# A change to a kernel

A Trainium2 kernel in Tile. Each change is traced through the code before it is run; then its result is given, and at the end why.

## The inputs

From the reference program:

~~~python
D_MODEL = 2048
BATCH = 1
SEQ = 256
DEPTH = 2
N_EVEN = (DEPTH + 1) // 2
N_ODD = DEPTH // 2
SB_HEADS = 8
SB_HEAD_DIM = 128
SB_WIDTH = SB_HEADS * SB_HEAD_DIM
SB_BLOCK = 128
GLA_HEADS = 8
GLA_DK = 64
GLA_DV = 128
GLA_K_WIDTH = GLA_HEADS * GLA_DK
GLA_V_WIDTH = GLA_HEADS * GLA_DV
GLA_GATE_RANK = 16
GLA_GATE_TAU = 16.0
GLA_CHUNK = 64
IN_SPLITS = [SB_WIDTH, 2 * SB_WIDTH, 3 * SB_WIDTH,
             3 * SB_WIDTH + GLA_K_WIDTH,
             3 * SB_WIDTH + 2 * GLA_K_WIDTH,
             3 * SB_WIDTH + 2 * GLA_K_WIDTH + GLA_V_WIDTH,
             3 * SB_WIDTH + 2 * GLA_K_WIDTH + 2 * GLA_V_WIDTH]
IN_WIDTH = 3 * SB_WIDTH + 2 * GLA_K_WIDTH + 2 * GLA_V_WIDTH + GLA_GATE_RANK
MIX_WIDTH = SB_WIDTH + GLA_V_WIDTH
S5_GROUP = 16
S5_GROUPS = D_MODEL // S5_GROUP
S5_STATE = 64
S5_DT_MIN = 1e-3
S5_DT_MAX = 1e-1
D_FF = ((8 * D_MODEL + 3 * 256 - 1) // (3 * 256)) * 256
NORM_EPS = 1e-6
kernel_name = "hybrid_stickbreak_gla_s5_trunk"
~~~

The reference program's inputs, by name, type and shape:

~~~text
x: float32 [1, 256, 2048]
norm_gains: float32 [2, 4, 2048]
w_in: float32 [1, 2048, 6160]
w_gate_up: float32 [1, 16, 512]
b_gate: float32 [1, 512]
gla_norm_gain: float32 [1, 1024]
w_out: float32 [1, 2048, 2048]
s5_lambda_re: float32 [1, 128, 64]
s5_lambda_im: float32 [1, 128, 64]
s5_log_step: float32 [1, 128]
s5_b_re: float32 [1, 128, 64, 16]
s5_b_im: float32 [1, 128, 64, 16]
s5_c_re: float32 [1, 128, 16, 64]
s5_c_im: float32 [1, 128, 16, 64]
s5_d: float32 [1, 2048]
w_glu: float32 [1, 2048, 4096]
w_ffn_in: float32 [2, 2048, 11264]
w_ffn_out: float32 [2, 5632, 2048]
~~~

## The kernel

This version passes the check below. Parts that the changes do not touch are left out, as marked.

~~~python
from contextlib import ExitStack
import numpy as np
import concourse.bass as bass
import concourse.tile as tile
from concourse import mybir
F32 = mybir.dt.float32
F32R = mybir.dt.float32r
I32 = mybir.dt.int32
AF = mybir.ActivationFunctionType
ALU = mybir.AluOpType
AX = mybir.AxisListType
PSUM = bass.MemoryType.PSUM
DRAM = bass.MemoryType.DRAM
D = 2048
KT = 16
DFF = 5632
EPS = 1e-6
EXPSET = "natural_log_exp_and_others"
def constants():
    i = np.arange(128)
    s, t = i[:, None], i[None, :]
    cols = [s == t, s >= t, s < t, np.ones((128, 128)), s < t]
    cols.append(s < 64)
    cols.append(s >= 64)
    cols.append(s % 16 == np.arange(16)[None, :])
    lev = [(s // (2 * b) == t // (2 * b)) & (s % (2 * b) < b) & (t % (2 * b) >= b) for b in (64, 32, 16, 8, 4, 2, 1)]
    return {"consts": np.concatenate([np.asarray(c, np.float32) for c in cols], axis=1),
            "masks": np.concatenate([np.asarray(c, np.float32) for c in lev], axis=1)}
C_ID, C_TRI, C_SB, C_ONE, C_PAR = 0, 128, 256, 384, 640
C_M16 = C_PAR + 2
C_W = C_M16 + 16
LOG2E = 1.4426950408889634
LN2 = (0.693145751953125, 1.4286068203094172e-06)
HALFPI = (1.5703125, 4.837512969970703125e-4, 7.549789954891882e-8)
MAGIC = 12582912.0
class Eng:
    def __init__(self, real, least, fixed, per):
        self.real, self.least, self.fixed, self.per, self.ns = real, least, fixed, per, 0.0
    def __getattr__(self, name):
        f = getattr(self.real, name)
        def call(*a, **k):
            out = a[0] if a else k.get("out")
            if hasattr(out, "shape") and name != "dma_start":
                self.ns += max(self.least, self.fixed + self.per * float(np.prod(out.shape[1:])))
            return f(*a, **k)
        return call
class Core:
    def __init__(self, nc):
        self.vector = Eng(nc.vector, 120.0, 70.0, 1.05)
        self.scalar = Eng(nc.scalar, 200.0, 200.0, 0.84)
        self.tensor, self.gpsimd, self.sync = nc.tensor, nc.gpsimd, nc.sync
class Stream:
    def __init__(self, nc, pool, raw_bufs, part_bufs):
        self.nc, self.pool = nc, pool
        self.raw_bufs, self.part_bufs = raw_bufs, part_bufs
        self.plan, self.loaded, self.split, self.used = [], [], [], 0
        self.limit, self.loans, self.lent = None, [], 0
        self.extra = []
        self.raw, self.free = set(), 0
    def add(self, w, k0, n0, kts):
        for c in range(0, kts, 4):
            self.plan.append((w, k0 + c * 128, n0))
    def buffer(self, name):
        return self.pool.tile([128, 4, 512], F32, tag="wraw", name=name, bufs=self.raw_bufs)
    def load(self):
        i = len(self.loaded)
        w, k, n = self.plan[i]
        t = self.buffer(f"wraw{i}")
        for c in ((0, 4),) if i else ((0, 2), (2, 4)):
            a, b = c
            self.nc.sync.dma_start(t[:, a:b], w[k + a * 128:k + b * 128, n:n + 512].rearrange("(c p) n -> p c n", p=128))
        self.loaded.append(t)
    def part(self, tag, name, dt=F32R):
        return self.pool.tile([128, 2, 512], dt, tag=tag, name=name, bufs=self.part_bufs)
    def convert(self, to=None):
# ... lines 76 to 80 left out
        if c in self.raw:
            self.split.append((raw, None))
            return
        hi, lo = to or (self.part("whi", f"whi{u}"), self.part("wlo", f"wlo{u}"))
        self.nc.scalar.copy(hi, raw)
        self.nc.vector.tensor_sub(lo, raw, hi.bitcast(F32))
        self.split.append((hi, lo))
        if half:
            self.reload()
    def fill(self, upto):
        upto = min(upto, 2 * len(self.plan))
        while len(self.split) < upto:
            self.convert()
    def fill_extra(self):
        if self.extra and len(self.split) // 2 < len(self.loaded):
            self.convert(self.extra.pop(0))
            return 1
        return 0
    def reload(self):
        end = len(self.plan) if self.limit is None else self.limit
        while True:
            while (self.used if self.free in self.raw else len(self.split)) >= 2 * self.free + 2:
                self.free += 1
            room = self.free + self.raw_bufs
            if len(self.loaded) < min(end, room):
                self.load()
            elif self.loans and len(self.loaded) == end and end + self.lent < room:
                self.loans.pop(0)()
                self.lent += 1
            else:
                break
    def next(self, ahead):
        self.fill(self.used + ahead)
        got, self.split[self.used] = self.split[self.used], None
        self.used += 1
        return got
class Kern:
    def __init__(self, tc, io):
        self.tc, self.nc, self.io = tc, Core(tc.nc), io
        self.bg, self.urgent, self.rest = [], [], []
        self.tail = None
    budget = 500.0
    ahead = 3
    def pump(self):
        v, a = self.nc.vector, self.nc.scalar
        v0, a0 = v.ns, a.ns
        self.step()
        for _ in range(len(self.bg)):
            g = self.bg.pop(0)
            more = True
            while more:
                if v.ns - v0 > self.budget or a.ns - a0 > self.budget:
                    self.bg.insert(0, g)
                    return
# ... lines 135 to 138 left out
            if g is not None:
                self.bg.append(g)
    def step(self):
        self.urgent = [g for g in self.urgent if next(g, self) is not self]
    def products(self, ps, acts, tb, u, part):
        hi, lo = part
        mm = self.nc.tensor.matmul
        if lo is None:
            for kk in range(2):
                k = 2 * u + kk
                mm(ps, lhsT=self.whole[k][:, tb * 128:(tb + 1) * 128], rhs=hi[:, kk, :], start=(k == 0), stop=(k == len(acts) - 1))
            return
        for kk in range(2):
            k = 2 * u + kk
            xh, xl = (a[:, tb * 128:(tb + 1) * 128] for a in acts[k])
            mm(ps, lhsT=xh, rhs=hi[:, kk, :], start=(k == 0), stop=False)
            mm(ps, lhsT=xh, rhs=lo[:, kk, :], start=False, stop=False)
            mm(ps, lhsT=xl, rhs=hi[:, kk, :], start=False, stop=(k == len(acts) - 1))
    def linear(self, blocks, acts, evac, opening=None, mid=None, hooks=None, spare=None):
        nc, ws = self.nc, self.ws
        units = len(acts) // 2
        G = 4
        for bi, nb in enumerate(blocks):
            closing = mid is not None and bi == len(blocks) - 1
            pt = self.plin([128, 2, 512])
            ps = [pt[:, 0, :], self.pbig([128, 512]) if closing else pt[:, 1, :]]
            def mm(tb, uu, part):
                self.products(ps[tb], acts, tb, uu, part)
            given = 0
            if closing and spare:
                ws.extra += spare()
            u = opening(mm) if bi == 0 and opening else 0
            end = units - G if closing else units
            while u < end:
                if bi == 0 and hooks and u in hooks:
                    hooks[u]()
                ws.reload()
                p = ws.next(self.ahead)
                mm(0, u, p)
                mm(1, u, p)
                if bi == 0 and hooks and u + 0.5 in hooks:
                    hooks[u + 0.5]()
                u += 1
                if closing and ws.extra:
                    ws.fill(ws.used + 4 + given)
                    given += ws.fill_extra()
                if u < units:
                    self.pump()
            if closing:
                ws.reload()
                parts = [ws.next(G - j) for j in range(G)]
                nc.scalar.preload_act_table(AF.Sqrt)
                for j in range(G):
                    mm(0, u + j, parts[j])
                if ws.limit is None:
                    ws.fill(ws.used + max(1, given))
                evac(nb, 0, ps[0])
                for j in range(G - 1):
                    mm(1, u + j, parts[j])
                mid()
                mm(1, units - 1, parts[-1])
                self.tail = lambda: evac(nb, 1, ps[1])
            else:
                evac(nb, 0, ps[0])
                evac(nb, 1, ps[1])
                self.pump()
    def pairwise(self, blocks, acts, evac, hooks):
# ... lines 206 to 208 left out
        for c in range(0, units, 2):
            for nb, p in zip(blocks, pt):
# ... lines 211 to 220 left out
                if c + 2 == units:
                    for tb in range(2):
                        evac(nb, tb, p[:, tb, :])
                    self.pump()
    def uid(self):
        self._n = getattr(self, "_n", 0) + 1
        return self._n
    def rstds(self, sums, width=D, between=None):
        nc = self.nc
        vs = [self.pool.tile([128, 4], F32, tag="rs", name=f"rs{self.uid()}", bufs=6) for _ in sums]
        cols = [[v[:, i:i + 1] for i in range(4)] for v in vs]
        for ss, (s, q, r, t) in zip(sums, cols):
            nc.vector.tensor_reduce(s, ss, axis=AX.X, op=ALU.add)
        for s, q, r, t in cols:
            nc.scalar.activation(q, s, AF.Sqrt, scale=1.0 / width, bias=self.eps)
        for s, q, r, t in cols:
            nc.vector.tensor_scalar(t, s, 1.0 / width, EPS, op0=ALU.mult, op1=ALU.add)
        if between:
            between()
        for s, q, r, t in cols:
            nc.vector.reciprocal(r, q)
        for s, q, r, t in cols:
            nc.vector.scalar_tensor_tensor(t, r, t, r, op0=ALU.mult, op1=ALU.mult)
        for s, q, r, t in cols:
            nc.vector.tensor_scalar(t, t, -0.5, 1.5, op0=ALU.mult, op1=ALU.add)
        for s, q, r, t in cols:
            nc.vector.tensor_mul(r, r, t)
        return [r for s, q, r, t in cols]
    def split_to(self, hi, lo, src, scale=None):
        nc = self.nc
        if scale is None:
            nc.scalar.copy(hi, src)
            nc.vector.tensor_sub(lo, src, hi.bitcast(F32))
        else:
            nc.scalar.activation(hi, src, AF.Identity, scale=scale)
            nc.vector.scalar_tensor_tensor(lo, src, scale, hi.bitcast(F32), op0=ALU.mult, op1=ALU.subtract)
    def new_x(self):
        self.xh = self.pool.tile([128, 16, 256], F32R, tag="XH", name=f"xh{self.uid()}")
        self.xl = self.pool.tile([128, 16, 256], F32R, tag="XL", name=f"xl{self.uid()}")
    def gcol(self, layer, n):
        return (layer * 4 + n) * 16
    def turn(self, tb, k4, gcol):
        p = self.pbig([128, 4, 128])
        for j in range(4):
            k = 4 * k4 + j
            self.nc.tensor.transpose(p[:, j, :], self.h[tb][:, k * 128:(k + 1) * 128], self.ident)
        self.turned(p, 4 * k4, slice(tb * 128, (tb + 1) * 128), gcol)
    def turned(self, p, k0, tok, gcol):
        nc = self.nc
        g = [self.gT[:, gcol + k0 + j:gcol + k0 + j + 1] for j in range(4)]
        for j in range(4):
            nc.scalar.activation(self.xh[:, k0 + j, tok], p[:, j, :], AF.Identity, scale=g[j])
        for j in range(4):
            hi = self.xh[:, k0 + j, tok]
            nc.vector.scalar_tensor_tensor(self.xl[:, k0 + j, tok], p[:, j, :], g[j], hi.bitcast(F32), op0=ALU.mult, op1=ALU.subtract)
    def plin(self, shape):
        return self.psum.tile(shape, F32, tag="lin", name=f"lin{self.uid()}", bufs=2)
    def pbig(self, shape):
        return self.psum.tile(shape, F32, tag="big", name=f"big{self.uid()}", bufs=2)
    def post(self, layer, which, final=False, hold=()):
        nc, pool = self.nc, self.pool
        gb = pool.tile([128, D], F32, tag="T8", name=f"gb{self.uid()}", bufs=3)
        nc.gpsimd.dma_start(gb, self.io["norm_gains"][layer, which:which + 1, :].to_broadcast([128, D]))
        yg = [pool.tile([128, D], F32, tag="T8", name=f"yg{self.uid()}", bufs=3) for _ in range(2)]
        ss = [pool.tile([128, 4], F32, tag="ss", name=f"ss{self.uid()}", bufs=4) for _ in range(2)]
        self.hss = [pool.tile([128, 4], F32, tag="hss", name=f"hss{self.uid()}", bufs=4) for _ in range(2)]
        def evac(nb, tb, ps):
            c = slice(nb * 512, (nb + 1) * 512)
            junk = self.junk()
            nc.scalar.activation(junk, ps, AF.Square, accum_out=ss[tb][:, nb:nb + 1])
            nc.vector.tensor_mul(yg[tb][:, c], ps, gb[:, c])
            if nb == 3 and tb == 0:
                close(0)
        def close(tb, r=None, blocks=range(4)):
            if r is None:
                (r,) = self.rstds([ss[tb]])
            def update(nb):
                c = slice(nb * 512, (nb + 1) * 512)
                h, y = self.h[tb][:, c], self.last.get((tb, nb), yg[tb][:, c])
                if final and tb == 0 and nb == 3:
                    nc.scalar.activation(y, y, AF.Identity, scale=r)
                    nc.gpsimd.tensor_add(h, y, h)
                else:
                    nc.vector.scalar_tensor_tensor(h, y, r, h, op0=ALU.mult, op1=ALU.add)
                if final:
                    nc.sync.dma_start(self.io["out"][0, tb * 128:(tb + 1) * 128, c], self.h[tb][:, c])
            for nb in blocks:
                if tb == 0 and nb in hold:
                    self.rest.append(lambda nb=nb: update(nb))
                else:
                    update(nb)
        self.last = {}
        self.close, self.yss = close, ss
        return evac, close, yg, gb, ss
    def junk(self):
        return self.pool.tile([128, 512], F32, tag="junk", name=f"junk{self.uid()}", bufs=1)
    def squares(self, tb, blocks=range(4)):
        for nb in blocks:
            self.nc.scalar.activation(self.junk(), self.h[tb][:, nb * 512:(nb + 1) * 512], AF.Square, accum_out=self.hss[tb][:, nb:nb + 1])
    def plan(self):
        io, ws = self.io, self.ws
        w = io["w_in"][0]
        for n0 in self.IN_ORDER:
            ws.add(w, 0, n0, 16)
        for k in (1024, 1536, 0, 512):
            for nb in range(2):
                ws.add(io["w_out"][0], k, nb * 512, 4)
        for nb in range(2, 4):
            ws.add(io["w_out"][0], 1024, nb * 512, 8)
            ws.add(io["w_out"][0], 0, nb * 512, 8)
        self.plan_ffn(0)
        self.glu_chunk = len(ws.plan)
        ws.raw = set(range(self.glu_chunk, self.glu_chunk + 4))
        for k in range(0, D, 512):
            for n0 in (D, 0):
                ws.add(io["w_glu"][0], k, n0, 4)
        for j in range(1, 4):
            ws.add(io["w_glu"][0], 0, D + j * 512, 16)
            ws.add(io["w_glu"][0], 0, j * 512, 16)
        self.plan_ffn(1)
    PARTS = ((0, 4), (4, 8), (8, 11))
    def plan_ffn(self, layer):
        io, ws = self.io, self.ws
        for a, b in self.PARTS:
            for j in range(a, b):
                ws.add(io["w_ffn_in"][layer], 0, j * 512, 16)
                ws.add(io["w_ffn_in"][layer], 0, DFF + j * 512, 16)
            for nb in range(4):
                ws.add(io["w_ffn_out"][layer], a * 512, nb * 512, (b - a) * 4)
    def ffn(self, layer, final, mid, enter):
        nc, tc = self.nc, self.tc
        with ExitStack() as stack:
            fp = ah = al = None
            rs, at = [None, None], {}
            gcol = self.gcol(layer, 2)
            def opening(mm):
                nonlocal fp, ah, al
                ws = self.ws
                parts = [ws.next(2)]
                self.tail()
                self.turn(0, 1, gcol)
                mm(0, 0, parts[0])
                parts.append(ws.next(2))
                mm(0, 1, parts[1])
                self.close(1, *self.rstds([self.yss[1]], between=lambda: ws.fill(ws.used + 2)))
                for j in (2, 3):
                    parts.append(ws.next(1))
                    mm(0, j, parts[j])
                self.turn(1, 0, gcol)
                self.turn(1, 1, gcol)
                for j in range(4):
                    mm(1, j, parts[j])
                    self.turn(j % 2, 2 + j // 2, gcol)
                    ws.fill(ws.used + (j > 0))
                enter()
                fp = stack.enter_context(tc.tile_pool(name=f"ffn{layer}", bufs=1))
                ah = fp.tile([128, 16, 256], F32R, tag="ah", name=f"ah{layer}")
                al = fp.tile([128, 16, 256], F32R, tag="al", name=f"al{layer}")
                return 4
            def stats():
                rs[:] = self.rstds(self.hss)
            def turn_a(a, k):
                yield
                p = self.pbig([128, 2, 4, 128])
                for tb in range(2):
                    for i in range(4):
                        nc.tensor.transpose(p[:, tb, i, :], a[:, tb, i * 128:(i + 1) * 128], self.ident)
                yield
                hi, lo = (t[:, k:k + 4, :].rearrange("p k (b t) -> p b k t", b=2) for t in (ah, al))
                self.split_to(hi, lo, p)
            for part, (a0, a1) in enumerate(self.PARTS):
                def evac_in(nb, tb, ps, a0=a0):
                    j, w = nb
                    if w == 0:
                        if tb == 0:
                            while self.urgent:
                                self.step()
                            at[0] = fp.tile([128, 2, 512], F32, tag="a", name=f"a{self.uid()}", bufs=1)
                        nc.scalar.activation(at[0][:, tb, :], ps, AF.Silu, scale=rs[tb])
                        return
                    a = at[0][:, tb, :]
                    nc.vector.scalar_tensor_tensor(a, ps, rs[tb], a, op0=ALU.mult, op1=ALU.mult)
                    if tb == 1:
                        self.urgent.append(turn_a(at[0], 4 * (j - a0)))
                self.linear([(j, w) for j in range(a0, a1) for w in range(2)], self.acts_x(), evac_in,
                            opening=opening if part == 0 else None, hooks={4.5: lambda: self.squares(0), 5.5: lambda: self.squares(1), 6.5: stats} if part == 0 else None)
                acts = [(ah[:, k, :], al[:, k, :]) for k in range(4 * (a1 - a0))]
                if part == 2:
                    self.got["in"] = True
                    if layer == 0:
                        self.ws.limit = self.glu_chunk
                if part == 0:
                    evac, close, yg, gb, ss = self.post(layer, 3, final, (2,) if final else ())
                    self.yg = yg
                def evac_out(nb, tb, ps, part=part):
                    y = yg[tb][:, nb * 512:(nb + 1) * 512]
                    if part == 0:
                        nc.scalar.copy(y, ps)
                        return
                    nc.vector.tensor_add(y, ps, y)
                    if part == 2:
                        nc.scalar.activation(self.junk(), y, AF.Square, accum_out=ss[tb][:, nb:nb + 1])
                        while self.rest:
                            self.rest.pop(0)()
                        z = y
                        if nb == 3 and not (final and tb == 0):
                            z = self.last[tb, nb] = ps
                        gain = lambda: nc.vector.tensor_mul(z, y, gb[:, nb * 512:(nb + 1) * 512])
                        if final and nb == 3 and tb == 1:
                            self.rest.append(gain)
                        else:
                            gain()
                        if nb == 3 and tb == 0:
                            close(0)
                self.linear(range(4), acts, evac_out, mid=mid if part == 2 else None)
    def build(self):
        nc, tc, io = self.nc, self.tc, self.io
        with tc.tile_pool(name="main", bufs=1) as pool, \
                tc.tile_pool(name="psum", bufs=2, space=PSUM) as psum, \
                tc.tile_pool(name="dram", bufs=1, space=DRAM) as dram, \
                tc.manual_schedule():
            self.pool, self.psum, self.dram = pool, psum, dram
            self.start()
            self.pools = ExitStack()
            self.layer0()
            def enter():
                self.pools.close()
                self.sp = self.pools.enter_context(tc.tile_pool(name="s5a", bufs=1))
                self.got = {}
                self.budget = 700.0
                self.bg.append(self.s5_prep())
            self.ffn(0, False, lambda: self.squares(0, (0, 1)), enter)
            assert not self.bg
            self.ahead = 3
            self.layer1()
            self.ffn(1, True, lambda: None, self.pools.close)
            self.tail()
            self.close(1, *self.rstds([self.yss[1]], between=self.rest.pop()))
    def start(self):
        nc, io, pool = self.nc, self.io, self.pool
        self.eps = pool.tile([128, 1], F32, name="eps")
        nc.vector.memset(self.eps, EPS)
        self.ws = Stream(nc, pool, 3, 5)
        self.plan()
        self.sel = pool.tile([128, C_W - C_PAR], F32, name="sel")
        ident = self.ident = pool.tile([128, 128], F32, name="ident")
        g = self.junk()[:, 0:128]
        nc.sync.dma_start(ident, io["consts"][:, C_ID:C_ID + 128])
        self.h = [pool.tile([128, D], F32, name=f"h{tb}") for tb in range(2)]
        for nb in range(4):
            for tb in range(2):
                nc.sync.dma_start(self.h[tb][:, nb * 512:(nb + 1) * 512], io["x"][0, tb * 128:(tb + 1) * 128, nb * 512:(nb + 1) * 512])
            if nb == 0:
                nc.sync.dma_start(g, io["norm_gains"].rearrange("l n (k p) -> (l n k) p", p=128))
            if nb < 3:
                self.ws.load()
        nc.sync.dma_start(self.sel, io["consts"][:, C_PAR:])
        self.gT = pool.tile([128, 128], F32, name="gT")
        self.gains = g
        self.new_x()
        self.hss = [pool.tile([128, 4], F32, tag="hss", name=f"hss_{tb}", bufs=4) for tb in range(2)]
    IN_ORDER = (3072, 3584, 4096, 4608, 5120, 5632, 0, 1024, 2048, 512, 1536, 2560)
    def t4(self, shape, what, dt=F32):
        return self.mp.tile(shape, dt, tag="T4", name=f"{what}{self.uid()}", bufs=6)
    def layer0(self):
        nc, tc, pool, io = self.nc, self.tc, self.pool, self.io
        nc.scalar.preload_act_table(AF.Sqrt)
        mp = self.pools.enter_context(tc.tile_pool(name="mix0", bufs=1))
        self.mp = mp
        self.cst = mp.tile([128, C_PAR - C_TRI], F32, name="cst")
        nc.sync.dma_start(self.cst, io["consts"][:, C_TRI:C_PAR])
        self.ones = self.cst[:, C_ONE - C_TRI:C_ONE - C_TRI + 128]
        self.og = mp.tile([128, 2, 8, 256], F32R, name="og")
        self.S = mp.tile([128, 3, 8, 128], F32, tag="S", name="S")
        self.qd = [mp.tile([128, 4, 2, 128], F32, name=f"qd{i}") for i in range(2)]
        for t in self.qd:
            nc.gpsimd.memset(t, 0.0)
        self.os = None
        self.got = {}
        rs, sc = [None, None], [None, None]
        def turn4(k4):
            p = self.pbig([128, 4, 256])
            for j in range(4):
                for tb in range(2):
                    k = 4 * k4 + j
                    nc.tensor.transpose(p[:, j, tb * 128:(tb + 1) * 128], self.h[tb][:, k * 128:(k + 1) * 128], self.ident)
            if k4 == 0:
                q = self.pbig([128, 128])
                nc.tensor.transpose(q, self.gains, self.ident)
                nc.vector.tensor_copy(self.gT, q)
                self.ws.fill(1)
            self.turned(p, 4 * k4, slice(0, 256), 0)
        def stats():
            rs[:] = self.rstds(self.hss)
            for t in range(2):
                s = mp.tile([128, 2], F32, name=f"sc{t}")
                nc.vector.tensor_scalar_mul(s[:, 0:1], rs[t], 64 ** -0.5)
                nc.vector.tensor_scalar_mul(s[:, 1:2], rs[t], 128 ** -0.5)
                sc[t] = s
            nc.scalar.preload_act_table_set(EXPSET)
        def evac(n0, tb, ps):
            scale = rs[tb]
            if n0 in (3072,):
                scale = sc[tb][:, 0:1]
            elif n0 in (0, 512):
                scale = sc[tb][:, 1:2]
            if n0 in (5120, 5632):
                return self.gla_gate(n0, tb, ps, scale)
            if n0 in (4096, 4608):
                dst = self.gv[:, tb, n0 - 4096:n0 - 3584]
            else:
                if tb == 0:
                    self.got["open"] = self.t4([128, 2, 512], f"tok{n0}_")
                dst = self.got["open"][:, tb, :]
            nc.scalar.activation(dst, ps, AF.Identity, scale=scale)
            if tb == 1:
                self.got[n0] = self.got.get("open")
        self.gv = pool.tile([128, 2, 1024], F32, tag="T8", name="gv", bufs=3)
        self.sr = pool.tile([128, 2, 1024], F32, tag="T8", name="sr", bufs=3)
        self.bg += [self.gla(rs), self.gla_levels(), self.sb_group(0), self.sb_group(1)]
        self.linear(self.IN_ORDER, self.acts_x(), evac, hooks={0: lambda: turn4(0), 1: lambda: turn4(1), 3: lambda: turn4(2), 5: lambda: turn4(3),
                                                                   4.5: lambda: self.squares(0), 5.5: lambda: self.squares(1), 6.5: stats})
        evac, close, yg, gb, ss = self.post(0, 1)
        self.run_until("gla")
        while self.os is None:
            self.pump()
        acts = [(o[:, 0, k, :], o[:, 1, k, :]) for o in (self.og, self.os) for k in range(8)]
        self.pairwise(range(2), acts, evac, {8: lambda: self.run_until("sb0"), 12: lambda: self.run_until("sb1")})
        self.ahead = 4
        self.linear(range(2, 4), acts, evac, mid=lambda: self.turn(0, 0, self.gcol(0, 2)),
                    spare=lambda: [[self.t4([128, 2, 512], "hl", F32R) for _ in range(2)] for _ in range(3)])
    def acts_x(self):
        return [(self.xh[:, k, :], self.xl[:, k, :]) for k in range(16)]
    def run_until(self, key):
        while key not in self.got:
            assert self.bg
            self.pump()
    def need(self, *keys):
        while not all(k in self.got for k in keys):
            yield
    def feat(self, src, dst):
        yield
        nc = self.nc
        p = self.pbig([128, 2, 4, 128])
        for tb in range(2):
            for j in range(4):
                nc.tensor.transpose(p[:, tb, j, :], src[:, tb, j * 128:(j + 1) * 128], self.ident)
        yield
        nc.vector.tensor_copy(dst.rearrange("p k (b t) -> p b k t", b=2), p)
    def softplus_neg_abs(self, dst, src):
        nc = self.nc
        nc.scalar.activation(dst, src, AF.Abs)
        nc.scalar.activation(dst, dst, AF.Exp, scale=-1.0)
        nc.scalar.activation(dst, dst, AF.Ln, bias=1.0)
    def gla_gate(self, n0, tb, ps, rs):
        nc = self.nc
        n = n0 - 5120
        if "grow" not in self.got:
            g = self.got["grow"] = self.t4([128, 1024], "grow")
            nc.gpsimd.dma_start(g, self.io["gla_norm_gain"].to_broadcast([128, 1024]))
        x = self.sr[:, tb, n:n + 512]
        nc.scalar.activation(x, ps, AF.Silu, scale=rs)
        nc.vector.tensor_mul(x, x, self.got["grow"][:, n:n + 512])
        if tb == 1:
            nc.scalar.preload_act_table_set(EXPSET)
            self.got[n0] = True
    def gla(self, rs):
# ... lines 588 to 591 left out
        wl = wlg[:, 0:256].rearrange("p (c n) -> p c n", c=16)
        nc.sync.dma_start(wl, io["w_in"][0][:, 6144:6160].rearrange("(c p) n -> p c n", p=128))
        wgu = wlg[0:16, 512:1024]
        nc.sync.dma_start(wgu, io["w_gate_up"][0])
        bg = mp.tile([128, 4], F32, name="bg")
        nc.sync.dma_start(bg, io["b_gate"].rearrange("o (f p) -> p (o f)", p=128))
        self.msk = mp.tile([128, 896], mybir.dt.int8, name="msk")
        mf = self.t4([128, 896], "mf")
        nc.sync.dma_start(mf, io["masks"])
        yield
        nc.scalar.copy(self.msk, mf)
        wp = self.t4([128, 2, 16, 16], "wlr_split", F32R)
        self.split_to(wp[:, 0], wp[:, 1], wl)
        dg = self.t4([128, 2, 128], "dg")
        for tb in range(2):
# ... lines 607 to 616 left out
        for tb in range(2):
# ... lines 618 to 651 left out
        S = [self.S[:, i] for i in range(3)]
        def products(out, la, ra, sa, ta, put):
            p = self.pbig([128, 8, 128])
            for f in range(4):
                for par in range(2):
                    pr = slice(par * 64, par * 64 + 64)
                    nc.tensor.matmul(p[:, 4 * par + f, :], lhsT=la[pr, f, sa:sa + 128], rhs=ra[pr, f, ta:ta + 128], start=True, stop=True)
            yield
            put(out, p)
        d = mp.tile([128, 2, 8], F32, name="qk")
# ... lines 662 to 665 left out
        for tb in range(2):
# ... lines 667 to 677 left out
            def later(x):
                return x.rearrange("p h (n two b) -> p h n two b", two=2, b=b)[:, :, :, 1, :]
# ... lines 680 to 690 left out
        o = pool.tile([128, 2, 1024], F32, tag="T8", name="go", bufs=3)
        oss = mp.tile([128, 16], F32, name="oss")
        for tb in range(2):
# ... lines 694 to 698 left out
            nc.scalar.copy(o[:, tb, :].rearrange("p (h d) -> p h d", h=8), p)
            sq = self.t4([128, 8, 128], "gsq")
            nc.scalar.activation(sq, p, AF.Square)
            yield
            nc.vector.tensor_reduce(oss[:, tb * 8:tb * 8 + 8], sq, axis=AX.X, op=ALU.add)
        self.got["scores"] = True
        yield
        v = mp.tile([128, 4, 16], F32, name="ors")
# ... lines 707 to 718 left out
        for tb in range(2):
# ... lines 720 to 728 left out
            tok = slice(tb * 128, (tb + 1) * 128)
            self.split_to(self.og[:, 0, :, tok], self.og[:, 1, :, tok], p)
        self.got["gla"] = True
    def gla_levels(self):
# ... lines 733 to 749 left out
            def view(t):
                return t.rearrange("p f (n w) -> p (f n) w", w=2 * b)
# ... lines 752 to 770 left out
    def sb_group(self, g):
# ... lines 772 to 783 left out
        W = []
        for pair in range(2):
# ... lines 786 to 810 left out
            nc.vector.scalar_tensor_tensor(z, z, 1.0, mask, op0=ALU.min, op1=ALU.mult)
            W.append(z)
        yield from self.need(2048 + g * 512)
        v = self.got.pop(2048 + g * 512)
        yield from self.need("scores")
        if self.os is None:
            self.os = mp.tile([128, 2, 8, 256], F32R, tag="S", name="os")
# ... lines 818 to 822 left out
        yield
        self.split_to(self.os[:, 0, 4 * g:4 * g + 4, :], self.os[:, 1, 4 * g:4 * g + 4, :], p)
        self.got[f"sb{g}"] = True
    def s5_prep(self):
        nc, sp, io = self.nc, self.sp, self.io
        V, dma = nc.vector, nc.sync.dma_start
        mul, add, sub = ALU.mult, ALU.add, ALU.subtract
        dram = self.dram
        self.win_d = dram.tile([16, 8, 2, 64, 128], F32, name="win_d")
        self.e_d = dram.tile([2, 64, 64, 288], F32, name="e_d")
        self.t_d = dram.tile([16, 8, 128, 128], F32, name="t_d")
        bb_d = dram.tile([2, 64, 64, 64], F32, name="bb_d")
        def st(what):
            return sp.tile([128, 2048], F32, tag="st", name=f"{what}{self.uid()}", bufs=2)
        def pw(shape, what):
            return sp.tile(shape, F32, tag="pw", name=f"{what}{self.uid()}", bufs=4)
# ... lines 839 to 847 left out
        lam = sp.tile([128, 2, 9, 64], F32, tag="lam", name="lam", bufs=1)
# ... lines 849 to 888 left out
        V.tensor_scalar_add(cs, cs, 1.0)
        m, q, cq, sq = sl[16], sl[17], sl[18], sl[19]
        V.tensor_scalar(m, k, 0.25, MAGIC, op0=mul, op1=add)
        V.tensor_scalar_add(m, m, -MAGIC)
# ... lines 893 to 896 left out
        V.tensor_scalar(m, m, -1.0, 2.0, op0=mul, op1=add)
        V.tensor_mul(sq, q, m)
        c1, s1, t = sl[20], sl[21], sl[22]
        V.tensor_mul(c1, cs, cq)
        V.tensor_mul(t, sn, sq)
        yield True
        V.tensor_sub(c1, c1, t)
        V.tensor_mul(s1, sn, cq)
        V.tensor_mul(t, cs, sq)
        V.tensor_add(s1, s1, t)
        L = [[lam[:, ri, mm] for mm in range(9)] for ri in range(2)]
# ... lines 908 to 949 left out
        self.lam8 = sp.tile([128, 4, 64], F32, name="lam8")
        dp = sp.tile([128, 16], F32, name="dp")
# ... lines 952 to 958 left out
        l16 = self.lam16 = sp.tile([128, 4, 64], F32, name="lam16")
# ... lines 960 to 969 left out
        B = st("B").rearrange("g (r h p) -> g r h p", r=2, h=16)
# ... lines 971 to 992 left out
        def flush():
            while late:
                late.pop(0)()
        win_g = self.win_d.rearrange("h j e g x -> (e g) h j x")
        def put(d, p0, o):
            for e in range(2):
                dma(d[e, p0:p0 + o.shape[1]].rearrange("p g x -> g p x"), o[64 * e:64 * e + 64])
        for p0 in range(0, 64, 8):
            flush()
            o = pw([128, 8, 2, 2, 16], "bb")
            for ri in range(2):
                for e in range(2):
                    nc.scalar.activation(o[:, :, ri, e, :], B[:, ri, :, p0:p0 + 8].rearrange("g h p -> g p h"), AF.Identity, scale=self.sel[:, e:e + 1])
            late.append(lambda o=o, p0=p0: put(bb_d, p0, o.rearrange("g p r e h -> g p (r e h)")))
            yield
        flush()
        C = st("C").rearrange("g (r p h) -> g r p h", r=2, p=64)
# ... lines 1010 to 1013 left out
        for p0 in range(0, 64, 2):
# ... lines 1015 to 1027 left out
            V.scalar_tensor_tensor(o1, o1, -1.0, t1, op0=mul, op1=sub)
            late.append(lambda o=o, p0=p0: put(self.e_d, p0, o.rearrange("g p r m h -> g p (r m h)")))
            yield
        flush()
# ... lines 1032 to 1035 left out
        def fetch(k):
            for d, s in ((t[:, 0:1152], self.e_d), (t[:, 1152:1408], bb_d)):
                n = d.shape[1]
                dma(d, s.rearrange("e p g x -> (e p) (g x)")[:, n * k:n * k + n])
        def win():
            late = []
            for h0 in range(0, 16, 4):
                b = [B[:, ri, h0:h0 + 4] for ri in range(2)]
                for j in range(8):
# ... lines 1045 to 1047 left out
                    if j == 7:
                        for ri in range(2):
                            nc.scalar.copy(o[:, :, ri, :], b[ri])
                    else:
                        l = [L[ri][7 - j].unsqueeze(1).to_broadcast([128, 4, 64]) for ri in range(2)]
                        tt = pw([128, 2, 4, 64], "tt")
# ... lines 1054 to 1059 left out
                        V.tensor_add(o[:, :, 1, :], o[:, :, 1, :], tt[:, 1])
                    late.append(lambda o=o, h0=h0, j=j: dma(win_g[:, h0:h0 + 4, 7 - j], o.rearrange("g h r p -> g h (r p)")))
                    yield
            late.pop(0)()
            self.got["win"] = True
        self.bg.append(win())
        nc.gpsimd.memset(kp[:, :, 0:112], 0.0)
        fetch(0)
# ... lines 1068 to 1085 left out
        t = self.pool.tile([128, 2, 2048], F32, tag="XH", name="ring23")
# ... lines 1087 to 1089 left out
        t = self.pool.tile([128, 4, 1024], F32, tag="XL", name="t0")
# ... lines 1091 to 1095 left out
        self.e_load(2, sp.tile([128, 4, 2, 144], F32, tag="lam", name="e2", bufs=1))
        def loan(u):
            self.wt.append(self.s5_load("w", u, self.ws.buffer(f"w{u}").rearrange("p c n -> p (c n)")))
        self.ws.loans += [lambda u=u: loan(u) for u in range(4, 7)]
    def s5_load(self, what, u, t, n=2):
        dma = self.nc.sync.dma_start
        if what == "w":
            t = t.rearrange("p (e g x) -> p e g x", e=2, g=8)
            dma(t, self.win_d.rearrange("h j e g x -> (h j) e g x")[:, :, 8 * u:8 * u + 8])
        else:
            dma(t.rearrange("p k x -> p (k x)"), self.t_d.rearrange("h j g x -> (h j) (g x)")[:, 1024 * u:1024 * (u + n)])
        return t
    def e_load(self, kt, t):
        self.e_at[kt] = t
        self.nc.sync.dma_start(t.rearrange("p q r x -> p (q r x)"), self.e_d.rearrange("e p g x -> (e p) (g x)")[:, 1152 * kt:1152 * kt + 1152])
        self.Et[kt] = [t[:, q] for q in range(4)]
    def e_halves(self, kt, ts):
        self.Et[kt], self.e_at[kt] = [], ts
        for i, t in enumerate(ts):
            self.nc.sync.dma_start(t.rearrange("p q r x -> p (q r x)"), self.e_d.rearrange("e p g x -> (e p) (g x)")[:, 1152 * kt + 576 * i:1152 * kt + 576 * i + 576])
            self.Et[kt] += [t[:, 0], t[:, 1]]
    def layer1(self):
        nc, tc, pool, ws = self.nc, self.tc, self.pool, self.ws
        un, ring, wt = self.yg, self.ring, self.wt
        def normed(tb, nb, r, eng):
            o, i = (t[tb][:, nb * 512:(nb + 1) * 512] for t in (un, self.h))
            if eng is nc.scalar:
                eng.activation(o, i, AF.Identity, scale=r)
            else:
                eng.tensor_scalar_mul(o, i, r)
        self.tail()
# ... lines 1127 to 1138 left out
        for nb, eng in enumerate((nc.vector, nc.scalar, nc.vector, nc.scalar)):
# ... lines 1140 to 1142 left out
        def t8(name):
            return pool.tile([128, 2048], F32, tag="T8", name=name, bufs=3)
        Tt, Et = self.Tt, self.Et
        def load_t(kt, t):
            n = t.shape[1] // 1024
            t = t.rearrange("p (k x) -> p k x", k=n)
            self.s5_load("t", kt, t, n)
            for i in range(n):
                Tt[kt + i] = t[:, i].rearrange("p (g x) -> p g x", g=8)
        def e_slot(t):
            return t[:, 0:1152].rearrange("p (q r x) -> p q r x", q=4, r=2)
        def part(what, i):
            return ws.part(("whi", "wlo")[i % 2], f"{what}{i}_", F32).rearrange("p c n -> p (c n)")
        wt.append(self.s5_load("w", 7, t8("w7")))
        for kt in range(4, 10):
            load_t(kt, part("t", kt))
        s5 = self.pools.enter_context(tc.tile_pool(name="s5b", bufs=1))
        def u4(name, dt=F32):
            return s5.tile([128, 1024], dt, tag="U", name=name, bufs=4)
        U = {}
        X = s5.tile([128, 4224], F32, tag="X", name="X").rearrange("p (c r g) -> p c r g", c=33, r=2)
# ... lines 1164 to 1166 left out
        def scan(hf):
            g = slice(32 * hf, 32 * hf + 32)
            def step(lam, N, P, t):
                nc.vector.tensor_mul(t[1], lam[1], P[..., ::-1, :])
                yield
                nc.vector.tensor_mul(t[0], lam[0], P)
                yield
                nc.vector.tensor_add(N, N, t[1])
                yield
                nc.vector.tensor_add(N, N, t[0])
                yield
            def pairs(c):
                l = [lam8[:, a, :, g].unsqueeze(1).to_broadcast([128, 15, 2, 32]) for a in range(2)]
                t = [u4(f"pt{hf}{c}{i}") if hf or c == 3 else part(f"pt{hf}{c}", i) for i in range(2)]
                t = [x[:, 0:960].rearrange("p (c r g) -> p c r g", r=2, g=32) for x in t]
                return step(l, X[:, c:c + 29:2, :, g], X[:, c - 1:c + 28:2, :, g], t)
            yield from pairs(2)
            lam = [lam16[:, a, :, g] for a in range(2)]
            for c in range(4, 32, 2):
                t = s5.tile([128, 2, 2, 32], F32, tag=f"sc{hf}", name=f"sc{hf}_{c}", bufs=2)
                yield from step(lam, X[:, c, :, g], X[:, c - 2, :, g], [t[:, 0], t[:, 1]])
            yield from pairs(3)
        def steps(sc, n, other=None):
            for _ in range(n):
                for i in range(4):
                    next(sc, None)
                    if other is not None and i > 1:
                        next(other, None)
        def tile_of(G):
            return (self.pbig if G < 2 else self.plin)
        def stage_a(G, tb):
            if tb == 0:
                Vt[G] = tile_of(G)([128, 4, 256])
            p = Vt[G]
            for k in range(4):
                kt = 4 * G + k
                nc.tensor.transpose(p[:, k, tb * 128:(tb + 1) * 128], un[tb][:, kt * 128:(kt + 1) * 128], self.ident)
        def stage_v(G):
            p = Vt[G]
            v = Vt[G] = part("v", G).rearrange("p (k e x) -> p k e x", k=4, e=2)
            for k in range(4):
                dst = v[:, k].rearrange("p e (h j) -> p j (e h)", j=8)
                nc.vector.transpose(dst, p[:, k].rearrange("p (c j) -> p j c", j=8)[:, ::-1])
        def stage_b(G):
            p = tile_of(G)([128, 4, 2, 128])
            for k in range(4):
                for e in range(2):
                    nc.tensor.transpose(p[:, k, e, :], Vt[G][:, k, e, :], self.ident)
            U[G] = u4(f"U{G}").rearrange("p (k e x) -> p k e x", k=4, e=2)
            nc.scalar.copy(U[G], p)
        def stage_x(G):
            p = tile_of(G)([128, 4, 2, 2, 64])
            Xt[G] = part("xt", G).rearrange("p (k r x) -> p k r x", k=4, r=2)
            for k in range(4):
                kt = 4 * G + k
                for e in range(2):
                    for q in range(4):
                        nc.tensor.matmul(p[32 * q:32 * q + 32, k, e], lhsT=U[G][:, k, e, 32 * q:32 * q + 32], rhs=wt[kt // 2][:, e, 4 * (kt % 2) + q, :], start=True, stop=True)
            copy = nc.vector.tensor_copy if G < 2 else nc.scalar.copy
            for k in range(4):
                copy(Xt[G][:, k].rearrange("p r (e s) -> p e r s", e=2), p[:, k])
        def stage_t(G):
            p = tile_of(G)([128, 2, 4, 128])
            for ri in range(2):
                for k in range(4):
                    nc.tensor.transpose(p[:, ri, k, :], Xt[G][:, k, ri, :], self.ident)
            for c0, c1, copy in ((0, 16, nc.scalar.copy), (16, 32, nc.vector.tensor_copy if G < 2 else nc.scalar.copy)):
                for ri in range(2):
                    dst = X[:, 1 + c0:1 + c1, ri, 16 * G:16 * G + 16].rearrange("p c (k q) -> p k q c", q=4)
                    copy(dst, p[:, ri].rearrange("p k (q c) -> p k q c", q=4)[:, :, :, c0:c1])
        def within(G):
            y = Y[G] = (self.plin if G < 2 else self.pbig)([128, 2, 4, 128])
            for k in range(4):
                kt = 4 * G + k
                for e in range(2):
                    for q in range(4):
                        nc.tensor.matmul(y[32 * q:32 * q + 32, e, k], lhsT=U[G][:, k, e, 32 * q:32 * q + 32],
                                         rhs=Tt[kt][:, 2 * q + e, :], start=(k == 0), stop=False, skip_group_check=True)
# ... lines 1245 to 1286 left out
        def out(G):
            for kt in range(4 * G, 4 * G + 4):
                et = Et.pop(kt)
                for ri in range(2):
                    for e in range(2):
                        pr = slice(64 * e, 64 * e + 64)
                        for q in range(4):
                            nc.tensor.matmul(Y[G][32 * q:32 * q + 32, e, kt % 4], lhsT=X[pr, 0:32, ri, 4 * kt + q], rhs=et[q][pr, ri, 16:144],
                                             start=False, stop=(kt % 4 == 3 and ri == 1), skip_group_check=True)
                if kt in (0, 1):
                    self.e_halves(kt + 8, self.e_at[kt])
# ... lines 1298 to 1307 left out
        def high(*Gs):
            for G in Gs:
                for k in (0, 2):
                    nc.scalar.copy(self.xh[:, 4 * G + k:4 * G + k + 2], g[G][:, k:k + 2])
        def low(*Gs):
            for G in Gs:
                for k in (0, 2):
                    s = slice(4 * G + k, 4 * G + k + 2)
                    nc.vector.tensor_sub(self.xl[:, s], g[G][:, k:k + 2], self.xh[:, s].bitcast(F32))
# ... lines 1317 to 1323 left out
        def later(G):
            def f():
                out(G)
                high(G)
                low(G)
            return f
        def first(G):
            def f():
                high(G)
                low(G)
            return f
        self.glu(s5, {6: later(2), 7: later(3), 9: first(0), 11: first(1)})
    def glu(self, s5, hooks):
        nc, ws = self.nc, self.ws
        got = {}
        def evac(nb, tb, ps):
            j, w = nb
            if w == 0:
                if tb == 0:
                    got["s"] = s5.tile([128, 2, 512], F32, tag="U", name=f"gsg{self.uid()}", bufs=4)
                nc.scalar.activation(got["s"][:, tb, :], ps, AF.Sigmoid)
                return
            if "p" not in got:
# ... lines 1347 to 1349 left out
            y = yg[tb][:, c]
            nc.vector.tensor_mul(y, ps, got["s"][:, tb, :])
            nc.scalar.activation(self.junk(), y, AF.Square, accum_out=ss[tb][:, j:j + 1])
            nc.vector.tensor_mul(y, y, gb[:, c])
            if j == 3 and tb == 0:
                close(0)
        def spare():
            t = [self.sp.tile([128, 4, 512], F32R, tag="st", name=f"hl{i}", bufs=2) for i in range(2)]
            t = [x[:, i:i + 2, :] for x in t for i in (0, 2)]
            x = s5.tile([128, 4224], F32R, tag="X", name="hlx")
            t += [x[:, i:i + 1024].rearrange("p (c n) -> p c n", c=2) for i in range(0, 4096, 1024)]
            return list(zip(t[::2], t[1::2]))
# ... lines 1362 to 1365 left out
INPUTS = ("x", "norm_gains", "w_in", "w_gate_up", "b_gate", "gla_norm_gain", "w_out", "s5_lambda_re", "s5_lambda_im",
          "s5_log_step", "s5_b_re", "s5_b_im", "s5_c_re", "s5_c_im", "s5_d", "w_glu", "w_ffn_in", "w_ffn_out")
def host_layout(inputs):
    arrays = {n: np.ascontiguousarray(inputs[n]) for n in INPUTS}
    for n in INPUTS:
        if n.startswith("s5_") and n != "s5_d":
            a = arrays[n][0]
            if a.ndim == 3:
                a = a.swapaxes(1, 2)
            arrays[n] = np.ascontiguousarray(a.reshape((64, 2) + a.shape[1:]).swapaxes(0, 1).reshape((1,) + a.shape))
    arrays.update(constants())
    return arrays
def kernel(**inputs):
    import concourse.bacc as bacc
    from concourse.bass_utils import run_bass_kernel_spmd
    nc = bacc.Bacc("TRN2", target_bir_lowering=False, num_devices=1)
    arrays = host_layout(inputs)
    io = {n: nc.dram_tensor(n, a.shape, mybir.dt.from_np(a.dtype), kind="ExternalInput").ap() for n, a in arrays.items()}
    io["out"] = nc.dram_tensor("out", (1, 256, D), F32, kind="ExternalOutput").ap()
    with tile.TileContext(nc) as tc:
        Kern(tc, io).build()
    return run_bass_kernel_spmd(nc, [arrays], core_ids=[0]).results[0]["out"]
~~~

## The check

Each version is built for the chip and then run in the instruction-level simulator with its race detector on. The run must end, and the outputs must be finite and agree with the reference within bounds. A version can fail by a data race, a semaphore race, a deadlock, NaN or inf, wrong values, a read of memory that it has not written, or a refusal by the build. The simulator fills memory that was never written with NaN and refuses most reads of bytes that still belong to an earlier tile. Tile gives a tile its slot at its first write; tiles of one tag take their slots in the order in which the code first writes them, while other ready work may be reordered; a deadlock over slots is found when the kernel is built.

## Change 1, to the kernel above

~~~diff
--- before.py
+++ after.py
@@ -388,8 +388,25 @@
                 yield
                 hi, lo = (t[:, k:k + 4, :].rearrange("p k (b t) -> p b k t", b=2) for t in (ah, al))
                 self.split_to(hi, lo, p)
+            def move_a(a, k):
+                yield
+                t = fp.tile([128, 4, 4, 2, 32], F32, tag="sq", name=f"sq{self.uid()}", bufs=2)
+                for tb in range(2):
+                    nc.vector.transpose(t[:, :, :, tb, :], a[:, tb, :].rearrange("p (k q c) -> p k q c", q=4, c=32))
+                yield
+                m = fp.tile([128, 4, 4, 2, 32], F32, tag="mv", name=f"mv{self.uid()}", bufs=2)
+                for i in range(4):
+                    for q in range(4):
+                        nc.sync.dma_start(m[32 * q:32 * q + 32, :, i], t[32 * i:32 * i + 32, :, q])
+                    yield
+                yield
+                yield
+                for tb in range(2):
+                    hi, lo = (t[:, k:k + 4, tb * 128:tb * 128 + 128].rearrange("p k (i c) -> p k i c", c=32) for t in (ah, al))
+                    self.split_to(hi, lo, m[:, :, :, tb, :])
+                    yield
             for part, (a0, a1) in enumerate(self.PARTS):
-                def evac_in(nb, tb, ps, a0=a0):
+                def evac_in(nb, tb, ps, a0=a0, a1=a1):
                     j, w = nb
                     if w == 0:
                         if tb == 0:
@@ -401,7 +418,7 @@
                     a = at[0][:, tb, :]
                     nc.vector.scalar_tensor_tensor(a, ps, rs[tb], a, op0=ALU.mult, op1=ALU.mult)
                     if tb == 1:
-                        self.urgent.append(turn_a(at[0], 4 * (j - a0)))
+                        self.urgent.append((move_a if final and j < a1 - 1 else turn_a)(at[0], 4 * (j - a0)))
                 self.linear([(j, w) for j in range(a0, a1) for w in range(2)], self.acts_x(), evac_in,
                             opening=opening if part == 0 else None, hooks={4.5: lambda: self.squares(0), 5.5: lambda: self.squares(1), 6.5: stats} if part == 0 else None)
                 acts = [(ah[:, k, :], al[:, k, :]) for k in range(4 * (a1 - a0))]
~~~

### Trace

1. The diff, hunk by hunk.
   - The new generator `move_a(a, k)` uses two tags in `fp`: "sq" `[128, 4, 4, 2, 32]` F32 and "mv" of the same shape, both bufs=2. It runs two `nc.vector.transpose`, sixteen `nc.sync.dma_start` and two `split_to` into `ah`/`al`. It touches no PSUM.
   - `evac_in` gains the default `a1=a1`.
   - The append picks `move_a` when `final and j < a1 - 1`, else `turn_a`. Layer 0 is unchanged. In layer 1 the parts (0,4), (4,8), (8,11) move j = 0,1,2, then 4,5,6, then 8,9; j = 3, 7, 10 still go through `turn_a`.

2. Is the index arithmetic a full transpose? The requirement, from `turn_a`, is `ah[p, k+kk, tb*128 + tok] = a[tok, tb, kk*128 + p]`. The Trainium skill says the DVE transpose works on independent 32×32 blocks.
   - With token 32i+c' and column kk*128+32q+c, `t[:, :, :, tb, :]` receives t[32i+c, kk, q, tb, c'] = a[32i+c', tb, kk*128+32q+c].
   - The DMA `m[32 * q:32 * q + 32, :, i]` from `t[32 * i:32 * i + 32, :, q]` gives m[32q+c, kk, i, tb, c'] = t[32i+c, kk, q, tb, c'].
   - Check i=0, q=0: diagonal, partitions 0–31. Check i=1, q=2: t partitions 32–63, column block 2, go to m partitions 64–95, index i=1. Check i=3, q=3: partitions 96–127 both sides.
   - The split writes `ah[:, k:k+4, tb*128:tb*128+128]` as `p k (i c) -> p k i c` from `m[:, :, :, tb, :]`. Partition 32q+c is the feature and 32i+c' the token, so the required formula holds.

3. Are all bytes of `t` and `m` written before being read? The transposes for tb=0 and tb=1 cover 2 × 4·4·32 = 1024 elements per partition, which is all of `t`. The DMAs cover four q quadrants by four i planes, each 4·2·32 = 256 elements, so 4 × 256 = 1024 per partition of `m`. No hole remains for NaN to show through.

4. Operand legality.
   - Transpose: input and output are both SBUF F32, `[128, 4, 4, 32]`. The strides of the output are 256, 64, 1, and 4·64 = 256, so the outer two fold into 16 blocks at step 64; the input folds to a contiguous 512. `stage_v` already transposes F32 blocks of width 32 with strided operands of one less dimension. The Trainium skill does not say how many dimensions this instruction accepts, but the pattern is equivalent to `[128, 16, 32]`.
   - DMA: source and destination are both `[32, 4, 2, 32]`. Partitions come from dim 0 alone, inner runs are 64 elements (256 bytes), and the dtype is F32 on both sides, so no cast is asked of the HWDGE queue.
   - Split: `nc.scalar.copy(hi, src)` writes F32R from F32, and `tensor_sub(lo, src, hi.bitcast(F32))` has two SBUF inputs, both starting at partition 0. That satisfies the warning about inputs starting in different quadrants.

5. Do Python names resolve correctly? In `move_a`, `t` is the tile, while `(t[...] for t in (ah, al))` has its own scope. `fp`, `ah`, `al` are bound by `opening` through `nonlocal`, and `evac_in` for j=0, w=1 is reached only after that opening returned 4. The expression `(move_a if final and j < a1 - 1 else turn_a)(...)` binds `a1` per part through the default.

6. Does a move finish before its result is read? The generator yields once first, then after the transposes, then four times in the DMA loop, twice idle and once after each split: ten yields, with the eleventh call returning the sentinel.
   - `step` retains a generator until `next(g, self)` returns `self`.
   - For j=0, the append occurs at w=1, tb=1. The next block is (1, 0), with a `pump` after most of its 16 units, enough to finish it. In any case `while self.urgent: self.step()` drains it at that block's tb=0 evacuation.
   - For j=6, the drain at j=7 precedes every out-projection matmul. For j=9, the drain at j=10 does the same.
   - The last j keeps `turn_a`, whose split arrives at its third step: one pump after evacuation, then pumps after out-projection units 0 and 1, while k = 12..15 are read at u = 6 and 7. In part 2 the last j writes k = 8..11, read at u = 4 and 5; part 2's first out block is not the closing one. That timing is unaltered.

7. Can the single "a" buffer be overwritten while the move still reads it? `at[0] = fp.tile(... tag="a" ... bufs=1)` is created after the drain loop, so the transposes that read the old tile are earlier in code. Its first write, the Silu activation, waits for that release. The DMAs read `t`, not `a`.

8. Slots of "sq" and "mv". One move is live at a time because of the drain. The third move (j=2) takes the slot of j=0, whose DMAs and splits were all emitted before the drain at j=1. Each release depends only on instructions earlier in the written order, so no slot cycle can form.

9. The added DMAs share `nc.sync` with weight loads. Can that close a loop? A move's DMA waits on the vector transposes, which wait on `at[0]`, which waits on matmuls whose weight loads were issued earlier. Later weight loads queue behind, and nothing the move needs is behind it. The sixteen DMAs write disjoint bytes of `m`, and `split_to` reads `m` as a tile, so Tile waits for all of them. HWDGE completion is not FIFO, yet every semaphore here is generated by Tile from tile accesses rather than inferred from queue order.

10. Does writing `ah`/`al` for part 1 collide with matmuls of part 0's out-projection? Those matmuls are emitted earlier, and Tile's tracking orders the scalar and vector writes after them. Within a part, k = 4(j−a0) keeps the moves in disjoint ranges 0–3, 4–7, 8–11, while `turn_a` has 12–15 (8–11 in part 2).

11. Space. New per partition: 2 × 4096 + 2 × 4096 = 16384 bytes. `fp` in layer 1 becomes 16384 + 16384 + 4096 + 16384 = 53248. During layer 0 the same main pool coexists with `mp`, whose printed tiles include og 16384, S/os 16384, qd 8192, T4 24576 and cst 2048, at least 67584. Since `self.pools.close` runs before `fp` opens in `ffn(1, ...)`, 53248 fits where 67584 already did.

12. Could the larger `fp` overlay something of s5a/s5b still to be read? The lent "hl" and "hlx" halves hold split weights running ahead of use. `given` reaches at most four, since four pairs are lent, and `ws.fill(ws.used + max(1, given))` stops at FFN units 0–3. The opening consumes `parts[0]` to `parts[3]` before `enter()`. Their last reads are therefore before the pool closes, and Tile orders the new first writes behind those releases. `glu` is partly left out, but its printed `spare` shows the four pairs.

13. Weighing. The mapping is exact, coverage is full, the drain precedes every consumer, and space has a proven bound. The riskiest new access is `split_to` reading `m` after sixteen quadrant DMAs; it closes because those are tracked tile writes of `m`. The remaining doubt is the four-dimensional operand of the vector transpose. The forecast is that the version passes.

Verdict before the run: it passes the check (chance of passing: 87 in 100).

### Result

The version passed the check. It also gave the right result on a Trainium2 chip.

## Why change 1 passed

A near version read memory that it had not written, or went out of bounds:

~~~text
RuntimeError: Attempt to read data for sbuf tensor ah1_11390 (id: 1531) accessed memory that's potentially conflicting with
  - hl0_11058 (line 1374, 
~~~

From that version to this one:

~~~diff
--- before.py
+++ after.py
@@ -407,5 +407,5 @@
                     yield
             for part, (a0, a1) in enumerate(self.PARTS):
-                def evac_in(nb, tb, ps, a0=a0):
+                def evac_in(nb, tb, ps, a0=a0, a1=a1):
                     j, w = nb
                     if w == 0:
@@ -419,5 +419,5 @@
                     nc.vector.scalar_tensor_tensor(a, ps, rs[tb], a, op0=ALU.mult, op1=ALU.mult)
                     if tb == 1:
-                        self.urgent.append((move_a if final else turn_a)(at[0], 4 * (j - a0)))
+                        self.urgent.append((move_a if final and j < a1 - 1 else turn_a)(at[0], 4 * (j - a0)))
                 self.linear([(j, w) for j in range(a0, a1) for w in range(2)], self.acts_x(), evac_in,
                             opening=opening if part == 0 else None, hooks={4.5: lambda: self.squares(0), 5.5: lambda: self.squares(1), 6.5: stats} if part == 0 else None)
~~~

The tightest point is when `ah` and `al` receive the last j of a part. `pump` begins with `self.step()`, one call of each urgent generator, and `move_a` emits its two `split_to` calls only in its 9th and 10th calls.

For j = 0, 1, 2 that lateness is harmless. One pump after the evacuation and seven in the next 8-unit block give 8 calls, then `while self.urgent:` finishes the rest before `at[0]` is renewed.

After the last j no such drain precedes the reader: `linear(range(4), acts, evac_out, ...)` follows directly. In part 0, unit 6 reads k = 12 and 13 after 7 calls (one plus units 0 to 5). `turn_a` splits in its 3rd call, after unit 1, so `j < a1 - 1` keeps that j right.

The near version used `move_a if final else turn_a`. Its matmuls were then written before the splits, and Tile cannot order a read behind a write that comes later in the code. Its message names a read of `ah1` over bytes of `hl0`, which by its name is the lent tile of `glu`'s `spare`. The reader is likely the first unit-6 matmul of part 0; the message names no instruction. The deciding rule comes from the check: such a read is refused.

The trace in hindsight. Step 6 decided it: the drain covers moved j, and `turn_a` serves the last.

Step 6 is false in "most of its 16 units, enough to finish it": `units = len(acts) // 2` gives 8, and 8 calls precede the drain, while the second split needs the 10th. Its fallback, the drain, is what holds.

Step 8 is false in "DMAs and splits were all emitted before the drain at j=1": the DMAs were (calls 3 to 6), but the splits fall inside the drain.

Step 13 calls `split_to` reading `m` the riskiest access; the near run points to the late write of `ah`.

The result settles the four-dimensional transpose operand for this shape, by the build and the chip run. Step 12 leans on `glu`, partly left out.

To carry over. When a generator advanced once per pump is replaced by a longer one, count its calls up to the write and compare them with the pumps before the first reader, separately for the last item, which no drain covers here.
